# A change to a kernel

A Trainium2 kernel in Tile. Each change is traced through the code before it is run; then its result is given, and at the end why.

## The inputs

From the reference program:

~~~python
D_MODEL = 2048
BATCH = 1
SEQ = 512
DEPTH = 1
CHUNK = 64
D_MIX = D_MODEL
D_HGRN = D_MIX // 2
HGRN_HEAD_DIM = 128
HGRN_HEADS = D_HGRN // HGRN_HEAD_DIM
D_SSM = D_MIX - D_HGRN
SSM_HEAD_DIM = 64
SSM_HEADS = D_SSM // SSM_HEAD_DIM
SSM_GROUPS = 4
SSM_HPG = SSM_HEADS // SSM_GROUPS
SSM_STATE = 128
SSM_CONV = 4
SSM_CONV_DIM = D_SSM + 2 * SSM_GROUPS * SSM_STATE
D_IN_PROJ = 4 * D_HGRN + D_SSM + SSM_CONV_DIM + SSM_HEADS
D_FF = 5632
FFN_CONV = 3
N_MOD = 6
EPS = 1e-6
DT_MIN = 1e-3
DT_MAX = 1e-1
A_MIN = 1.0
A_MAX = 16.0
kernel_name = 'hybrid_hgrn2_ssd_convffn_adaln'
_first_inputs = setup_inputs
_narrow_inputs = setup_inputs
~~~

The reference program's inputs, by name, type and shape:

~~~text
x: float32 [1, 512, 2048]
c: float32 [1, 2048]
w_mod: float32 [1, 2048, 12288]
b_mod: float32 [1, 12288]
norm1_w: float32 [1, 2048]
w_in: float32 [1, 2048, 7184]
hgrn_lb: float32 [2, 1024]
hgrn_gnorm_w: float32 [1, 1024]
ssd_conv_w: float32 [1, 4, 2048]
ssd_conv_b: float32 [1, 2048]
ssd_dt_bias: float32 [1, 16]
ssd_a_log: float32 [1, 16]
ssd_d: float32 [1, 16]
ssd_norm_w: float32 [1, 1024]
w_out: float32 [1, 2048, 2048]
norm2_w: float32 [1, 2048]
ffn_w_up: float32 [1, 2048, 11264]
ffn_conv_w: float32 [1, 3, 11264]
ffn_conv_b: float32 [1, 11264]
ffn_w_down: float32 [1, 5632, 2048]
final_norm_w: float32 [2048]
~~~

## The kernel

This version passes the check below. Parts that the changes do not touch are left out, as marked.

~~~python
from contextlib import ExitStack
import concourse.bass as bass
from concourse import mybir
from concourse._compat import with_exitstack
from concourse.masks import make_identity
F32 = mybir.dt.float32
F32R = mybir.dt.float32r
I8 = mybir.dt.int8
AF = mybir.ActivationFunctionType
ALU = mybir.AluOpType
PSUM = bass.MemoryType.PSUM
P = 128
S = 512
NT = S // P
D = 2048
KT = D // P
DH = 1024
HEADS = 8
GROUPS = 4
HPG = 4
HD = 64
DFF = 5632
NF = DFF // P
EPS = 1e-6
C_Q, C_F, C_V, C_G, C_Z, C_X, C_B, C_C, C_DT = 0, 1024, 2048, 3072, 4096, 5120, 6144, 6656, 7168
SEGMENTS = ((0, 0, 2), (1, 0, 4), (0, 2, 6), (1, 4, 8), (0, 6, 12), (1, 8, 16), (0, 12, 16))
LEVELS = (1, 2, 4, 8, 16, 32, 64)
@with_exitstack
def hybrid_block_kernel(
# ... lines 30 to 34 left out
):
# ... lines 36 to 38 left out
    wmod, win, wout, wup, wdn = w_mod[0], w_in[0], w_out[0], ffn_w_up[0], ffn_w_down[0]
    cst = ctx.enter_context(tc.tile_pool(name="cst", bufs=1))
    big = ctx.enter_context(tc.tile_pool(name="big", bufs=15))
    wst = ctx.enter_context(tc.tile_pool(name="wst", bufs=3))
    modp = ctx.enter_context(tc.tile_pool(name="modp", bufs=3))
    tmp = ctx.enter_context(tc.tile_pool(name="tmp", bufs=10))
    sml = ctx.enter_context(tc.tile_pool(name="sml", bufs=3))
    psa = ctx.enter_context(tc.tile_pool(name="psa", bufs=6, space=PSUM))
    psm = ctx.enter_context(tc.tile_pool(name="psm", bufs=2, space=PSUM))
    uid = [0]
    def nm(s):
        uid[0] += 1
        return f"{s}_{uid[0]}"
    def E(dtype=F32, name="e"):
        return big.tile([P, 2048], dtype, tag="e", name=nm(name))
    def T(name="t", dtype=F32):
        return tmp.tile([P, 512], dtype, tag="t", name=nm(name))
    def ACC(name="acc"):
        return psa.tile([P, 512], F32, tag="acc", name=nm(name))
    def MIS(name="mis"):
        return psm.tile([P, 512], F32, tag="mis", name=nm(name))
    def SM(cols, name="s"):
        return sml.tile([P, cols], F32, tag=f"s{cols}", name=nm(name))
    def CT(shape, name, dtype=F32):
        return cst.tile(shape, dtype, tag=name, name=name)
    V, A, G, PE = nc.vector, nc.scalar, nc.gpsimd, nc.tensor
    def bc(ap, shape):
        return ap.unsqueeze(len(ap.shape)).broadcast_to(shape)
    ident = CT([P, P], "ident")
# ... lines 68 to 74 left out
    V.tensor_copy(out=tri64, in_=tri)
# ... lines 76 to 81 left out
    V.tensor_copy(out=l1m[0:64, 0:64], in_=suf[0:64, 0:64])
    V.tensor_scalar(out=l1m[64:128, 64:128], in0=tri[64:128, 64:128], scalar1=-1.0, scalar2=None, op0=ALU.mult)
# ... lines 84 to 86 left out
    one8 = tmp.tile([P, 256], I8, tag="t", name="one8")
    V.memset(one8, 1)
    for h in LEVELS:
        nb = P // (2 * h)
        m = CT([P, 256], f"lm{h}", I8)
        G.affine_select(out=m, in_=one8, pattern=[[0, 4], [-2 * h, nb], [0, h]], base=0,
                        channel_multiplier=1, compare_op=ALU.is_ge, fill=0.0)
        G.affine_select(out=m, in_=m, pattern=[[0, 4], [2 * h, nb], [0, h]], base=h - 1,
                        channel_multiplier=-1, compare_op=ALU.is_ge, fill=0.0)
        lmask[h] = m
    def vec_t(parts, name):
        rows = T(name + "r")
        n = sum(k for _, k in parts)
        r = 0
        for ap, k in parts:
            nc.scalar.dma_start(out=rows[r:r + k, 0:P], in_=ap)
            r += k
        ps = MIS()
        PE.transpose(out=ps[:, 0:n], in_=rows[0:n, 0:P], identity=ident[0:n, 0:n])
        t = CT([P, n], name)
        V.tensor_copy(out=t, in_=ps[:, 0:n])
        return t
    def r1(ap):
        return ap.rearrange("o (r p) -> (o r) p", p=P)
    def r2(ap):
        return ap.rearrange("o w (r p) -> (o w r) p", p=P)
    cT = vec_t([(r1(c), KT)], "cT")
    csig = SM(KT)
    A.activation(out=csig, in_=cT, func=AF.Sigmoid)
    V.tensor_tensor(out=cT, in0=cT, in1=csig, op=ALU.mult)
    p1 = vec_t([(r1(b_mod), 96), (r1(norm1_w), 16), (r1(norm2_w), 16)], "p1")
    bT, n1T, n2T = p1[:, 0:96], p1[:, 96:112], p1[:, 112:128]
    p2 = vec_t([(r1(hgrn_gnorm_w), 8), (r1(ssd_norm_w), 8), (r2(ssd_conv_w), 64), (r1(ssd_conv_b), 16),
                (hgrn_lb.rearrange("l (r p) -> (l r) p", p=P), 16)], "p2")
    gnT, snT, cwT, cbT = p2[:, 0:8], p2[:, 8:16], p2[:, 16:80], p2[:, 80:96]
    lb0, lb1 = p2[:, 96:104], p2[:, 104:112]
    lmx = SM(8)
    V.tensor_tensor(out=lmx, in0=lb0, in1=lb1, op=ALU.max)
    lbT, omlT = CT([P, 8], "lbT"), CT([P, 8], "omlT")
    le0, le1 = SM(8), SM(8)
    V.tensor_tensor(out=le0, in0=lb0, in1=lmx, op=ALU.subtract)
    V.tensor_tensor(out=le1, in0=lb1, in1=lmx, op=ALU.subtract)
    A.activation(out=le0, in_=le0, func=AF.Exp)
    A.activation(out=le1, in_=le1, func=AF.Exp)
    V.tensor_tensor(out=le1, in0=le1, in1=le0, op=ALU.add)
    V.reciprocal(out=le1, in_=le1)
    V.tensor_tensor(out=lbT, in0=le0, in1=le1, op=ALU.mult)
    V.tensor_scalar(out=omlT, in0=lbT, scalar1=-1.0, scalar2=1.0, op0=ALU.mult, op1=ALU.add)
    dtb = CT([16, 1], "dtb")
    nc.scalar.dma_start(out=dtb, in_=ssd_dt_bias.rearrange("o h -> h o"))
    an = CT([16, 1], "an")
    nc.scalar.dma_start(out=an, in_=ssd_a_log.rearrange("o h -> h o"))
    A.activation(out=an, in_=an, func=AF.Exp)
    V.tensor_scalar(out=an, in0=an, scalar1=-1.0, scalar2=None, op0=ALU.mult)
    dskip = CT([P, 16], "dskip")
    nc.scalar.dma_start(out=dskip, in_=ssd_d[0].partition_broadcast(P))
    def wchunk(dram, k0, nk, pieces):
        raw = wst.tile([P, 2, 512], F32, tag="raw", name=nm("raw"))
        hi = wst.tile([P, 2, 512], F32R, tag="hi", name=nm("whi"), bufs=2)
        lo = wst.tile([P, 2, 512], F32R, tag="lo", name=nm("wlo"), bufs=2)
        o = w = 0
        parts = []
        for c0, n in pieces:
            nc.sync.dma_start(
                out=raw[:, 0:nk, o:o + n],
                in_=dram[k0 * P:(k0 + nk) * P, c0:c0 + n].rearrange("(k p) n -> p k n", p=P))
            if n < P:
                shp = [P, nk, P // n, n]
                parts.append((hi[:, 0:nk, o:o + P].rearrange("p k (r n) -> p k r n", n=n),
                              lo[:, 0:nk, o:o + P].rearrange("p k (r n) -> p k r n", n=n),
                              raw[:, 0:nk, o:o + n].unsqueeze(2).broadcast_to(shp)))
            else:
                w = o + n
            o += n
        if w:
            parts.insert(0, (hi[:, 0:nk, 0:w], lo[:, 0:nk, 0:w], raw[:, 0:nk, 0:w]))
        with tc.high_priority(offset=600):
            for h_, l_, r_ in parts:
                A.copy(out=h_, in_=r_)
                V.tensor_tensor(out=l_, in0=r_, in1=h_.bitcast(F32), op=ALU.subtract)
        return hi, lo
    def mm3(ps, lh, ll, rh, rl, first, last):
        PE.matmul(out=ps, lhsT=lh, rhs=rh, start=first, stop=False)
        PE.matmul(out=ps, lhsT=lh, rhs=rl, start=False, stop=False)
        PE.matmul(out=ps, lhsT=ll, rhs=rh, start=False, stop=last)
    def mod_acc(u):
        acc = modp.tile([P, 512], F32, tag="macc", name=nm("macc"), bufs=2)[:, 0:256]
        for q in range(4):
            m = modp.tile([P, 4, 256], F32, tag="m", name=nm("m"))
            nc.sync.dma_start(out=m, in_=wmod[q * 512:(q + 1) * 512, u * 256:(u + 1) * 256].rearrange(
                "(k p) n -> p k n", p=P))
            for k in range(4):
                kt = 4 * q + k
                if kt == 0:
                    V.tensor_scalar(out=acc, in0=m[:, k, :], scalar1=cT[:, kt:kt + 1], scalar2=None, op0=ALU.mult)
                else:
                    V.scalar_tensor_tensor(out=acc, in0=m[:, k, :], scalar=cT[:, kt:kt + 1], in1=acc,
                                           op0=ALU.mult, op1=ALU.add)
        return acc
    modT = CT([P, 64], "modT")
    MCOL = {0: 0, 1: 16, 3: 32, 4: 48}
    def mod_col(part, j2):
        acc = mod_acc(part * 8 + j2)
        ps = MIS()
        for i in range(2):
            PE.matmul(out=ps[:, i:i + 1], lhsT=acc[:, i * P:(i + 1) * P], rhs=ones[:, 0:1], start=True, stop=True)
        k = 2 * j2
        o = MCOL[part] + k
        V.tensor_tensor(out=modT[:, o:o + 2], in0=ps[:, 0:2], in1=bT[:, part * 16 + k:part * 16 + k + 2], op=ALU.add)
        if part in (1, 4):
            nT = n1T if part == 1 else n2T
            V.scalar_tensor_tensor(out=modT[:, o:o + 2], in0=modT[:, o:o + 2], scalar=1.0, in1=nT[:, k:k + 2],
                                   op0=ALU.add, op1=ALU.mult)
    def mod_pair(j2):
        acc = modp.tile([P, 512], F32, tag="macc", name=nm("macc"), bufs=2)
        for q in range(8):
            m = modp.tile([P, 2, 512], F32, tag="m", name=nm("m"))
            for i, part in enumerate((1, 0)):
                c0 = part * D + j2 * 256
                nc.sync.dma_start(out=m[:, :, i * 256:(i + 1) * 256],
                                  in_=wmod[q * 256:(q + 1) * 256, c0:c0 + 256].rearrange("(k p) n -> p k n", p=P))
            for k in range(2):
                kt = 2 * q + k
                if kt == 0:
                    V.tensor_scalar(out=acc, in0=m[:, k, :], scalar1=cT[:, kt:kt + 1], scalar2=None, op0=ALU.mult)
                else:
                    V.scalar_tensor_tensor(out=acc, in0=m[:, k, :], scalar=cT[:, kt:kt + 1], in1=acc,
                                           op0=ALU.mult, op1=ALU.add)
        ps = MIS()
        for i in range(4):
            PE.matmul(out=ps[:, i:i + 1], lhsT=acc[:, i * P:(i + 1) * P], rhs=ones[:, 0:1], start=True, stop=True)
        k = 2 * j2
        V.tensor_tensor(out=modT[:, 16 + k:18 + k], in0=ps[:, 0:2], in1=bT[:, 16 + k:18 + k], op=ALU.add)
        V.scalar_tensor_tensor(out=modT[:, 16 + k:18 + k], in0=modT[:, 16 + k:18 + k], scalar=1.0,
                               in1=n1T[:, k:k + 2], op0=ALU.add, op1=ALU.mult)
        V.tensor_tensor(out=modT[:, k:k + 2], in0=ps[:, 2:4], in1=bT[:, k:k + 2], op=ALU.add)
    gates = {}
    def gate_tile(part):
        g = modp.tile([P, 2048], F32, tag="gate", name=nm("gate"), bufs=1)
        nc.scalar.dma_start(out=g, in_=b_mod[0, part * D:(part + 1) * D].partition_broadcast(P))
        gates[part] = g
    def mod_row(part, j2):
        acc = mod_acc(part * 8 + j2)
        ps = MIS()
        PE.matmul(out=ps[:, 0:256], lhsT=ones, rhs=acc, start=True, stop=True)
        g = gates[part][:, j2 * 256:(j2 + 1) * 256]
        V.tensor_tensor(out=g, in0=g, in1=ps[:, 0:256], op=ALU.add)
    def rstd_of(ssq, n, width):
        ms = SM(n, "ms")
        V.tensor_scalar(out=ms, in0=ssq, scalar1=1.0 / width, scalar2=EPS, op0=ALU.mult, op1=ALU.add)
        r = SM(n, "rstd")
        G.tensor_tensor(out=r, in0=ms, in1=expo[:, 0:n], op=ALU.pow)
        return r
    def rstd_bcast(rs):
        ps = MIS()
        for t in range(NT):
            PE.matmul(out=ps[:, t * P:(t + 1) * P], lhsT=rs[:, t:t + 1].broadcast_to([P, P]), rhs=ident,
                      start=True, stop=True)
        b = T("rstdb")
        A.copy(out=b, in_=ps)
        return b
    def transposed_one(src, dst, q, t, evac):
        ps = MIS()
        for j in range(4):
            PE.transpose(out=ps[:, j * P:(j + 1) * P], in_=src[:, (4 * q + j) * P:(4 * q + j + 1) * P], identity=ident)
        o = dst.rearrange("p (j s) -> p j s", j=4)[:, :, t * P:(t + 1) * P]
        i = ps.rearrange("p (j s) -> p j s", j=4)
        if evac % 2:
            A.copy(out=o, in_=i)
        else:
            V.tensor_copy(out=o, in_=i)
    def transposed(src_tiles, dst, q, evac):
        for t in range(NT):
            transposed_one(src_tiles[t], dst, q, t, t + evac)
    def modulate(src, kt, rb, a, sh, hi, lo):
        t = T("hm")
        V.scalar_tensor_tensor(out=t, in0=src, scalar=a, in1=rb, op0=ALU.mult, op1=ALU.mult)
        A.activation(out=hi, in_=t, func=AF.Identity, bias=sh)
        V.scalar_tensor_tensor(out=lo, in0=t, scalar=sh, in1=hi.bitcast(F32), op0=ALU.add, op1=ALU.subtract)
    xs_ = []
    for t in range(NT):
        xt = E(name="x")
        nc.sync.dma_start(out=xt, in_=xd[t * P:(t + 1) * P, :])
        xs_.append(xt)
    xT = [E(name="xT") for _ in range(4)]
    for t in range(NT):
        pq = SM(4, "pq")
        for j in range(4):
            junk = T("junk")
            A.activation(out=junk, in_=xs_[t][:, j * 512:(j + 1) * 512], func=AF.Square, accum_out=pq[:, j:j + 1])
        sq = SM(1, "sq")
        V.tensor_reduce(out=sq, in_=pq, op=ALU.add, axis=mybir.AxisListType.X)
        r = rstd_of(sq, 1, D)
        V.tensor_scalar(out=xs_[t], in0=xs_[t], scalar1=r, scalar2=None, op0=ALU.mult)
        for q in range(4):
            transposed_one(xs_[t], xT[q], q, t, q + t)
    hhi = [None] * KT
    hlo = [None] * KT
    htiles = {}
    def h_slot(kt):
        q, j = divmod(kt, 4)
        if j == 0:
            htiles[q] = (E(F32R, "hhi"), E(F32R, "hlo"))
        hi, lo = htiles[q]
        hhi[kt], hlo[kt] = hi[:, j * 512:(j + 1) * 512], lo[:, j * 512:(j + 1) * 512]
    def make_h1(kt):
        h_slot(kt)
        t = T("hm")
        src = xT[kt // 4][:, (kt % 4) * 512:(kt % 4 + 1) * 512]
        A.activation(out=t, in_=src, func=AF.Identity, scale=modT[:, 16 + kt:17 + kt], bias=modT[:, kt:kt + 1])
        A.copy(out=hhi[kt], in_=t)
        V.tensor_tensor(out=hlo[kt], in0=t, in1=hhi[kt].bitcast(F32), op=ALU.subtract)
    def make_h2(kt, src, rb):
        h_slot(kt)
        modulate(src, kt, rb, modT[:, 48 + kt:49 + kt], modT[:, 32 + kt:33 + kt], hhi[kt], hlo[kt])
    ytile = []
    def yv(t):
        return ytile[t // 2].rearrange("p (t f) -> p t f", t=2)[:, t % 2, :]
    xbc = {}
    def ssd_block(ps, g, which):
        ch = {0: 2 * g, 1: 2 * g + 1, 2: 8 + g, 3: 12 + g}[which]
        y = T("cy")
        A.activation(out=y, in_=ps, func=AF.Identity, scale=cwT[:, 48 + ch:49 + ch], bias=cbT[:, ch:ch + 1])
        for k in (1, 2, 3):
            V.scalar_tensor_tensor(out=y[:, k:], in0=ps[:, :S - k], scalar=cwT[:, (3 - k) * 16 + ch:(3 - k) * 16 + ch + 1],
                                   in1=y[:, k:], op0=ALU.mult, op1=ALU.add)
        sg = T("csg")
        A.activation(out=sg, in_=y, func=AF.Sigmoid)
        V.tensor_tensor(out=xbc[g][:, which, :], in0=y, in1=sg, op=ALU.mult)
# ... lines 316 to 318 left out
    e3 = CT([P, 3, 64], "e3")
    def ssd_dt(ps):
        n = 16
        xb, r, e, z, z2, p = (T(s) for s in ("xb", "re", "en", "zz", "z2", "pp"))
        xb, r, e, z, z2, p = (t[0:n, :] for t in (xb, r, e, z, z2, p))
        A.activation(out=xb, in_=ps[0:n, :], func=AF.Identity, bias=dtb)
        V.scalar_tensor_tensor(out=e, in0=xb, scalar=-1.0, in1=xb, op0=ALU.mult, op1=ALU.min)
        A.activation(out=e, in_=e, func=AF.Exp)
        V.tensor_scalar(out=z, in0=e, scalar1=2.0, scalar2=None, op0=ALU.add)
        V.reciprocal(out=z, in_=z)
        V.tensor_tensor(out=z, in0=z, in1=e, op=ALU.mult)
        V.tensor_tensor(out=z2, in0=z, in1=z, op=ALU.mult)
        V.tensor_scalar(out=p, in0=z2, scalar1=1.0 / 19, scalar2=None, op0=ALU.mult)
        for k in (17, 15, 13, 11, 9, 7, 5, 3):
            V.scalar_tensor_tensor(out=p, in0=p, scalar=1.0 / k, in1=z2, op0=ALU.add, op1=ALU.mult)
        V.scalar_tensor_tensor(out=p, in0=p, scalar=1.0, in1=z, op0=ALU.add, op1=ALU.mult)
        V.tensor_scalar(out=r, in0=xb, scalar1=0.0, scalar2=None, op0=ALU.max)
        V.scalar_tensor_tensor(out=r, in0=p, scalar=2.0, in1=r, op0=ALU.mult, op1=ALU.add)
        V.tensor_scalar(out=xb, in0=r, scalar1=an, scalar2=None, op0=ALU.mult)
        pt = MIS()
        for t in range(NT):
            PE.transpose(out=pt[:, t * 16:(t + 1) * 16], in_=r[:, t * P:(t + 1) * P], identity=ident[0:16, 0:16])
            PE.transpose(out=pt[:, 64 + t * 16:64 + (t + 1) * 16], in_=xb[:, t * P:(t + 1) * P], identity=ident[0:16, 0:16])
        V.tensor_copy(out=dtt, in_=pt[:, 0:64])
        V.tensor_copy(out=dta, in_=pt[:, 64:128])
        pc = MIS()
        for i, m in enumerate((tri, suf, ones, tri64, l1m)):
            PE.matmul(out=pc[:, i * 64:(i + 1) * 64], lhsT=m, rhs=dta, start=True, stop=True)
        A.activation(out=e3.rearrange("p a b -> p (a b)"), in_=pc[:, 0:192], func=AF.Exp)
        V.tensor_scalar(out=negb[:, :, :, 0].rearrange("p h c -> p c h"),
                        in0=pc[:, 192:256].rearrange("p (c h) -> p c h", h=16),
                        scalar1=-1.0, scalar2=None, op0=ALU.mult)
        V.tensor_copy(out=negb[:, :, :, 1].rearrange("p h c -> p c h"),
                      in_=pc[:, 256:320].rearrange("p (c h) -> p c h", h=16))
    def ssd_mix(g):
# ... lines 354 to 357 left out
        dt3 = dtt.rearrange("p (c h) -> p c h", h=16)
        hs = slice(4 * g, 4 * g + 4)
        if not ytile:
            ytile.extend([E(name="y"), E(name="y")])
        ea = E(name="xdt")
        xdt = ea[:, 0:1024].rearrange("p (c f) -> p c f", c=4)
        xdec = ea[:, 1024:2048].rearrange("p (c f) -> p c f", c=4)
        bt = T("bt").rearrange("p (c n) -> p c n", c=4)
        cbm = T("cbm").rearrange("p (c t) -> p c t", c=4)
        mt = E(name="mm").rearrange("p (h c t) -> p h c t", h=4, c=4)
        for cp in range(2):
            ps = MIS()
            for cc in range(2):
# ... lines 371 to 385 left out
        ps = MIS()
        for t in range(NT):
            PE.transpose(out=ps[:, t * P:(t + 1) * P], in_=xb[:, 2, t * P:(t + 1) * P], identity=ident)
        A.copy(out=bt, in_=ps.rearrange("p (c f) -> p c f", c=4))
        ps = MIS()
# ... lines 391 to 393 left out
        V.tensor_tensor(out=cbm, in0=ps.rearrange("p (c t) -> p c t", c=4),
                        in1=tri.unsqueeze(1).broadcast_to([P, 4, P]), op=ALU.mult)
        for h in range(4):
            hh = 4 * g + h
            ps = MIS()
            for cch in range(4):
                PE.matmul(out=ps[:, cch * P:(cch + 1) * P],
                          lhsT=dta[:, cch * 16 + hh:cch * 16 + hh + 1].broadcast_to([P, P]), rhs=tri64,
                          start=True, stop=True)
            m = mt[:, h, :, :].rearrange("p c (b t) -> p (c b) t", b=2)
            V.tensor_tensor(out=m, in0=ps.rearrange("p (a t) -> p a t", a=8),
                            in1=bc(negb[:, hh, :, :].rearrange("p c b -> p (c b)"), [P, 8, 64]), op=ALU.add)
            mf = mt[:, h, :, :].rearrange("p c t -> p (c t)")
            V.tensor_scalar(out=mf, in0=mf, scalar1=0.0, scalar2=None, op0=ALU.min)
            A.activation(out=mf, in_=mf, func=AF.Exp)
            V.tensor_tensor(out=mf, in0=mf, in1=cbm.rearrange("p c t -> p (c t)"), op=ALU.mult)
        hprev = None
        for cch in range(4):
            ps = MIS()
            for h in range(4):
                PE.matmul(out=ps[:, h * HD:(h + 1) * HD], lhsT=mt[:, h, cch, :],
                          rhs=xdt[:, cch, h * HD:(h + 1) * HD], start=True, stop=True)
            if cch > 0:
                PE.matmul(out=ps[:, 256:512], lhsT=xb[:, 3, cch * P:(cch + 1) * P], rhs=hprev, start=True, stop=True)
            yo = yv(cch)[:, g * 256:(g + 1) * 256]
            if cch > 0:
# ... lines 420 to 438 left out
    vtiles = {}
    orstd = CT([P, 8, 4], "orstd")
    def ov(t):
        return otile[t // 2].rearrange("p (t f) -> p t f", t=2)[:, t % 2, :]
    def hgrn_f(ps, h):
        f, k = T("F"), T("K")
        A.activation(out=f, in_=ps, func=AF.Sigmoid)
        V.tensor_scalar(out=f, in0=f, scalar1=omlT[:, h:h + 1], scalar2=lbT[:, h:h + 1], op0=ALU.mult, op1=ALU.add)
        A.activation(out=k, in_=ps, func=AF.Sigmoid, scale=-1.0)
        V.tensor_scalar(out=k, in0=k, scalar1=omlT[:, h:h + 1], scalar2=None, op0=ALU.mult)
        return f, k
    def hgrn_q(ps):
        q = T("q")
        A.activation(out=q, in_=ps, func=AF.Sigmoid)
        V.tensor_tensor(out=q, in0=q, in1=ps, op=ALU.mult)
        return q
    def hgrn_mix(h, f, k, q):
        vt = vtiles[h // 4].rearrange("p (c n) -> p c n", c=4)[:, :, (h % 4) * P:(h % 4 + 1) * P]
        att = T("att")
        ps = MIS()
        for cch in range(4):
            sl = slice(cch * P, (cch + 1) * P)
            PE.matmul(out=ps[:, sl], lhsT=k[:, sl], rhs=q[:, sl], start=True, stop=True)
        V.tensor_tensor(out=att.rearrange("p (c t) -> p c t", c=4), in0=ps.rearrange("p (c t) -> p c t", c=4),
                        in1=ident.unsqueeze(1).broadcast_to([P, 4, P]), op=ALU.mult)
        qd = T("Q")
        V.tensor_tensor(out=qd, in0=q, in1=f, op=ALU.mult)
        tt = T("T")
        tcur, toff = f, 0
        for lv in LEVELS:
            nb = S // (2 * lv)
            ps = MIS()
            npc = P // (2 * lv)
# ... lines 472 to 477 left out
            V.copy_predicated(out=av, mask=lmask[lv].rearrange("p (b j) -> p b j", j=lv),
                              data=ps[:, 0:256].rearrange("p (b j) -> p b j", j=lv))
            tv = tcur.rearrange("p (b two) -> p b two", two=2)
            V.tensor_tensor(out=qv[:, :, 1, :], in0=qv[:, :, 1, :], in1=bc(tv[:, :, 0], [P, nb, lv]), op=ALU.mult)
            V.tensor_tensor(out=kv[:, :, 0, :], in0=kv[:, :, 0, :], in1=bc(tv[:, :, 1], [P, nb, lv]), op=ALU.mult)
            tn = tt[:, toff:toff + nb]
            toff += nb
            V.tensor_tensor(out=tn, in0=tv[:, :, 0], in1=tv[:, :, 1], op=ALU.mult)
            tcur = tn
        kt_ = T("Kt")
        ps = MIS()
        for cch in range(4):
            PE.transpose(out=ps[:, cch * P:(cch + 1) * P], in_=k[:, cch * P:(cch + 1) * P], identity=ident)
        A.copy(out=kt_, in_=ps)
        po = MIS()
        st = None
        for cch in range(4):
# ... lines 495 to 509 left out
        for cch in range(4):
# ... lines 511 to 515 left out
        V.tensor_copy(out=orstd[:, h, :], in_=r)
    def feat_group(pieces, blocks, chunk_src=win, kts=range(0, KT, 2), accs=None, span=(0, KT)):
        accs = accs or [ACC() for _ in blocks]
        for k0 in kts:
            hi, lo = wchunk(chunk_src, k0, 2, pieces)
            for kk in range(2):
                kt = k0 + kk
                for a_, b_ in zip(accs, blocks):
                    lh, ll = hi[:, kk, b_], lo[:, kk, b_]
                    mm3(a_, lh, ll, hhi[kt], hlo[kt], kt == span[0], kt == span[1] - 1)
        return accs
    def tok_group(dram, c0, lhi, llo, order):
        accs = [ACC() for _ in range(NT)]
        n = len(order)
        for i in range(0, n, 2):
            hi, lo = wchunk(dram, order[i], 2, [(c0, 512)])
            for kk in range(2):
                kt = order[i] + kk
                for t in range(NT):
                    ts = slice(t * P, (t + 1) * P)
                    mm3(accs[t], lhi[kt][:, ts], llo[kt][:, ts], hi[:, kk, :], lo[:, kk, :],
                        i + kk == 0, i + kk == n - 1)
        return accs
    def bl(i):
        return slice(i * P, (i + 1) * P)
    sets = {
        0: [([(C_X, 256), (C_B, P), (C_C, P)], [(0, 0), (0, 1), (0, 2), (0, 3)]),
            ([(C_X + 256, 256)], [(1, 0), (1, 1)])],
        1: [([(C_X + 512, 256), (C_B + 2 * P, P), (C_C + 2 * P, P)], [(2, 0), (2, 1), (2, 2), (2, 3)]),
            ([(C_B + P, P), (C_C + P, P)], [(1, 2), (1, 3)])],
    }
    for g in range(3):
        xbc[g] = E(name="xbc").rearrange("p (b s) -> p b s", b=4)
    seen = set()
    have = 0
    for st, k0, k1 in SEGMENTS:
        accs = [[ACC() for _ in b] for _, b in sets[st]]
        for ka in range(k0, k1, 2):
            if ka == have:
                mod_pair(ka // 2)
                make_h1(ka)
                make_h1(ka + 1)
                have += 2
            for (pieces, blocks), ac in zip(sets[st], accs):
                feat_group(pieces, [bl(i) for i in range(len(blocks))], kts=[ka], accs=ac, span=(k0, k1))
        for (_, blocks), ac in zip(sets[st], accs):
            for (g, w), a_ in zip(blocks, ac):
                d_ = xbc[g][:, w, :]
                if st not in seen:
                    A.copy(out=d_, in_=a_)
                else:
                    V.tensor_tensor(out=d_, in0=d_, in1=a_, op=ALU.add)
                if k1 == KT:
                    ssd_block(d_, g, w)
        seen.add(st)
    gate_tile(2)
    todo = [(2, j) for j in range(8)] + [(4, j) for j in range(8)] + [(3, j) for j in range(8)]
    def background(n):
        for _ in range(n):
            if todo:
                part, j = todo.pop(0)
                (mod_row if part in (2, 5) else mod_col)(part, j)
    accs = feat_group([(C_DT, 16)], [bl(0)])
    ssd_dt(accs[0])
    accs = feat_group([(C_X + 768, 256), (C_B + 3 * P, P), (C_C + 3 * P, P)], [bl(i) for i in range(4)])
    ssd_mix(0)
    xbc[3] = E(name="xbc").rearrange("p (b s) -> p b s", b=4)
    for i in range(4):
        ssd_block(accs[i], 3, i)
    background(1)
    ssd_mix(1)
    pend = [lambda: ssd_mix(2), lambda: ssd_mix(3)]
    def flush(n=99):
        while pend and n:
            pend.pop(0)()
            n -= 1
    otile.extend([E(name="o"), E(name="o")])
    for grp in range(2):
        accs = tok_group(win, C_V + 512 * grp, hhi, hlo, list(range(KT)))
        vt = E(name="v")
        vtiles[grp] = vt
        for t in range(NT):
            A.copy(out=vt[:, t * 512:(t + 1) * 512], in_=accs[t])
        flush(1)
        background(2)
        for pr in range(2):
            h0 = 4 * grp + 2 * pr
            accs = feat_group([(C_F + P * h0, 256), (C_Q + P * h0, 256)], [bl(i) for i in range(4)])
            fk = [hgrn_f(accs[i], h0 + i) for i in range(2)]
            q = [hgrn_q(accs[2 + i]) for i in range(2)]
            for i in range(2):
                pend.append(lambda h=h0 + i, a=fk[i], b=q[i]: hgrn_mix(h, a[0], a[1], b))
            flush()
            background(2)
    for j in range(2):
        accs = tok_group(win, C_Z + 512 * j, hhi, hlo, list(range(KT)))
        ysq = SM(8, "ysq")
        for t in range(NT):
# ... lines 614 to 622 left out
        for t in range(NT):
            yo = yv(t)[:, j * 512:(j + 1) * 512]
            for i in range(2):
                V.tensor_scalar(out=yo[:, i * 256:(i + 1) * 256], in0=yo[:, i * 256:(i + 1) * 256],
                                scalar1=r[:, 2 * t + i:2 * t + i + 1], scalar2=None, op0=ALU.mult)
        background(2)
    for j in range(2):
        accs = tok_group(win, C_G + 512 * j, hhi, hlo, list(range(KT)))
        for t in range(NT):
            sg = T("gs")
# ... lines 633 to 642 left out
    def make_mix(kt):
        q, j = divmod(kt, 4)
        if q not in mt_:
            mt_[q] = (E(F32R, "mhi"), E(F32R, "mlo"))
        hi, lo = mt_[q][0][:, j * 512:(j + 1) * 512], mt_[q][1][:, j * 512:(j + 1) * 512]
        mhi[kt], mlo[kt] = hi, lo
        src, col, w = (ov, kt, gnT[:, kt:kt + 1]) if kt < 8 else (yv, kt - 8, snT[:, kt - 8:kt - 7])
        ps = MIS()
        for t in range(NT):
            PE.transpose(out=ps[:, t * P:(t + 1) * P], in_=src(t)[:, col * P:(col + 1) * P], identity=ident)
        A.activation(out=hi, in_=ps, func=AF.Copy, scale=w)
        V.scalar_tensor_tensor(out=lo, in0=ps, scalar=w, in1=hi.bitcast(F32), op0=ALU.mult, op1=ALU.subtract)
# ... lines 655 to 662 left out
    x1T = []
    ssq2 = CT([P, 4, 4], "ssq2")
    for q in range(4):
        accs = tok_group(wout, q * 512, mhi, mlo, order)
        cs = slice(q * 512, (q + 1) * 512)
        for t in range(NT):
            m = T("g1")
            V.tensor_tensor(out=m, in0=accs[t], in1=gates[2][:, cs], op=ALU.mult)
            V.tensor_tensor(out=x1[t][:, cs], in0=x1[t][:, cs], in1=m, op=ALU.add)
            A.activation(out=m, in_=x1[t][:, cs], func=AF.Square, accum_out=ssq2[:, t, q:q + 1])
        x1T.append(E(name="x1T"))
        transposed(x1, x1T[q], q, q)
        background(2)
    background(99)
    ssqs = SM(4, "ssq")
    V.tensor_reduce(out=ssqs, in_=ssq2, op=ALU.add, axis=mybir.AxisListType.X)
# ... lines 679 to 685 left out
        rows = T("fr")
        nc.scalar.dma_start(out=rows[0:2 * NF, 0:P], in_=fw[i * 2 * NF:(i + 1) * 2 * NF, :])
        ps = MIS()
        PE.transpose(out=ps[:, 0:2 * NF], in_=rows[0:2 * NF, 0:P], identity=ident[0:2 * NF, 0:2 * NF])
        V.tensor_copy(out=fcw[:, i * 2 * NF:(i + 1) * 2 * NF], in_=ps[:, 0:2 * NF])
    rows = T("fr")
    nc.scalar.dma_start(out=rows[0:2 * NF, 0:P], in_=r1(ffn_conv_b))
    ps = MIS()
    PE.transpose(out=ps[:, 0:2 * NF], in_=rows[0:2 * NF, 0:P], identity=ident[0:2 * NF, 0:2 * NF])
    V.tensor_copy(out=fcb, in_=ps[:, 0:2 * NF])
    gate_tile(5)
    todo.extend((5, j) for j in range(8))
    ahi, alo = [None] * NF, [None] * NF
    def conv3(ps, ch):
        y = T("fy")
        A.activation(out=y, in_=ps, func=AF.Identity, scale=fcw[:, 4 * NF + ch:4 * NF + ch + 1], bias=fcb[:, ch:ch + 1])
        V.scalar_tensor_tensor(out=y[:, 1:], in0=ps[:, :S - 1], scalar=fcw[:, 2 * NF + ch:2 * NF + ch + 1], in1=y[:, 1:],
                               op0=ALU.mult, op1=ALU.add)
        V.scalar_tensor_tensor(out=y[:, 2:], in0=ps[:, :S - 2], scalar=fcw[:, ch:ch + 1], in1=y[:, 2:],
                               op0=ALU.mult, op1=ALU.add)
        return y
    def up(u):
        f0 = 2 * u
        accs = feat_group([(f0 * P, 256), (DFF + f0 * P, 256)], [bl(0), bl(2), bl(1), bl(3)], chunk_src=wup)
        unit = E(F32R, "act")
        for i in range(2):
            f = f0 + i
            yg = conv3(accs[2 * i], f)
            yv_ = conv3(accs[2 * i + 1], NF + f)
            A.activation(out=yg, in_=yg, func=AF.Silu)
            V.tensor_tensor(out=yg, in0=yg, in1=yv_, op=ALU.mult)
            ahi[f], alo[f] = unit[:, i * 512:(i + 1) * 512], unit[:, 1024 + i * 512:1024 + (i + 1) * 512]
            A.copy(out=ahi[f], in_=yg)
            V.tensor_tensor(out=alo[f], in0=yg, in1=ahi[f].bitcast(F32), op=ALU.subtract)
    ssq3 = CT([P, 4, 4], "ssq3")
    def down(p, last):
        for q in range(4):
            accs = tok_group(wdn, q * 512, ahi, alo, list(range(4 * p, 4 * p + 4)))
            cs = slice(q * 512, (q + 1) * 512)
            for t in range(NT):
                m = T("g2")
                V.tensor_tensor(out=m, in0=accs[t], in1=gates[5][:, cs], op=ALU.mult)
                V.tensor_tensor(out=x1[t][:, cs], in0=x1[t][:, cs], in1=m, op=ALU.add)
                if last:
                    A.activation(out=m, in_=x1[t][:, cs], func=AF.Square, accum_out=ssq3[:, t, q:q + 1])
    NP = NF // 4
# ... lines 732 to 746 left out
    V.tensor_reduce(out=ssqs, in_=ssq3, op=ALU.add, axis=mybir.AxisListType.X)
# ... lines 748 to 754 left out
_INS = ['x', 'c', 'w_mod', 'b_mod', 'norm1_w', 'w_in', 'hgrn_lb', 'hgrn_gnorm_w', 'ssd_conv_w', 'ssd_conv_b',
        'ssd_dt_bias', 'ssd_a_log', 'ssd_d', 'ssd_norm_w', 'w_out', 'norm2_w', 'ffn_w_up', 'ffn_conv_w',
        'ffn_conv_b', 'ffn_w_down', 'final_norm_w']
_OUTS = [((1, 512, 2048), 'float32')]
def kernel(**inputs):
# ... lines 760 to 765 left out
    for name in _INS:
        a = _np.ascontiguousarray(inputs[name])
        arrays[f"in_{name}_dram"] = a
        args.append(nc.dram_tensor(f"in_{name}_dram", a.shape, mybir.dt.from_np(a.dtype), kind="ExternalInput").ap())
    for i, (shape, dtype) in enumerate(_OUTS):
        import numpy as np
        args.append(nc.dram_tensor(f"out_{i}_dram", shape, mybir.dt.from_np(np.dtype(dtype)), kind="ExternalOutput").ap())
# ... lines 773 to 777 left out
~~~

## The check

Each version is built for the chip and then run in the instruction-level simulator with its race detector on. The run must end, and the outputs must be finite and agree with the reference within bounds. A version can fail by a data race, a semaphore race, a deadlock, NaN or inf, wrong values, a read of memory that it has not written, or a refusal by the build. The simulator fills memory that was never written with NaN and refuses most reads of bytes that still belong to an earlier tile. Tile gives a tile its slot at its first write; tiles of one tag take their slots in the order in which the code first writes them, while other ready work may be reordered; a deadlock over slots is found when the kernel is built. The race detector takes semaphore waits and drains, with what follows from them, as order. Queue order serves between TensorE's matmuls and transposes, except in the row-tile case below; on another engine it does not order a compute instruction's write after an earlier compute instruction's read, whatever the distance. It also counts as data races, when nothing orders them, two engines on one PSUM bank and 32-partition quadrant, reads included; two matmuls from different row tiles of one tiling mode into one bank and quadrant; and two Pool instructions in which different Q7 cores both read or both write the same 16 partitions, the cores being counted from each operand's start partition. A wait on an engine's compute instruction covers its earlier compute instructions. Most reads of SBUF or PSUM bytes last written under another tensor's name are refused, padding included.

## Change 1, to the kernel above

~~~diff
--- before.py
+++ after.py
@@ -23,7 +23,8 @@
 NF = DFF // P
 EPS = 1e-6
 C_Q, C_F, C_V, C_G, C_Z, C_X, C_B, C_C, C_DT = 0, 1024, 2048, 3072, 4096, 5120, 6144, 6656, 7168
-SEGMENTS = ((0, 0, 2), (1, 0, 4), (0, 2, 6), (1, 4, 8), (0, 6, 12), (1, 8, 16), (0, 12, 16))
+SEGMENTS = ((0, 0, 2), (1, 0, 2), (2, 0, 4), (1, 2, 6), (0, 2, 8), (2, 4, 10), (1, 6, 12), (0, 8, 16), (2, 10, 16),
+            (1, 12, 16))
 LEVELS = (1, 2, 4, 8, 16, 32, 64)
 @with_exitstack
 def hybrid_block_kernel(
@@ -39,8 +40,8 @@
     wmod, win, wout, wup, wdn = w_mod[0], w_in[0], w_out[0], ffn_w_up[0], ffn_w_down[0]
     cst = ctx.enter_context(tc.tile_pool(name="cst", bufs=1))
     big = ctx.enter_context(tc.tile_pool(name="big", bufs=15))
-    wst = ctx.enter_context(tc.tile_pool(name="wst", bufs=3))
-    modp = ctx.enter_context(tc.tile_pool(name="modp", bufs=3))
+    wst = ctx.enter_context(tc.tile_pool(name="wst", bufs=6))
+    modp = ctx.enter_context(tc.tile_pool(name="modp", bufs=2))
     tmp = ctx.enter_context(tc.tile_pool(name="tmp", bufs=10))
     sml = ctx.enter_context(tc.tile_pool(name="sml", bufs=3))
     psa = ctx.enter_context(tc.tile_pool(name="psa", bufs=6, space=PSUM))
@@ -49,8 +50,8 @@
     def nm(s):
         uid[0] += 1
         return f"{s}_{uid[0]}"
-    def E(dtype=F32, name="e"):
-        return big.tile([P, 2048], dtype, tag="e", name=nm(name))
+    def E(dtype=F32, name="e", tag="e"):
+        return big.tile([P, 2048], dtype, tag=tag, name=nm(name), bufs={"e": 12, "y": 2, "a": 1}[tag])
     def T(name="t", dtype=F32):
         return tmp.tile([P, 512], dtype, tag="t", name=nm(name))
     def ACC(name="acc"):
@@ -94,12 +95,12 @@
         G.affine_select(out=m, in_=m, pattern=[[0, 4], [2 * h, nb], [0, h]], base=h - 1,
                         channel_multiplier=-1, compare_op=ALU.is_ge, fill=0.0)
         lmask[h] = m
-    def vec_t(parts, name):
+    def vec_t(parts, name, q=nc.gpsimd):
         rows = T(name + "r")
         n = sum(k for _, k in parts)
         r = 0
         for ap, k in parts:
-            nc.scalar.dma_start(out=rows[r:r + k, 0:P], in_=ap)
+            q.dma_start(out=rows[r:r + k, 0:P], in_=ap)
             r += k
         ps = MIS()
         PE.transpose(out=ps[:, 0:n], in_=rows[0:n, 0:P], identity=ident[0:n, 0:n])
@@ -110,36 +111,10 @@
         return ap.rearrange("o (r p) -> (o r) p", p=P)
     def r2(ap):
         return ap.rearrange("o w (r p) -> (o w r) p", p=P)
-    cT = vec_t([(r1(c), KT)], "cT")
+    cT = vec_t([(r1(c), KT)], "cT", nc.scalar)
     csig = SM(KT)
     A.activation(out=csig, in_=cT, func=AF.Sigmoid)
     V.tensor_tensor(out=cT, in0=cT, in1=csig, op=ALU.mult)
-    p1 = vec_t([(r1(b_mod), 96), (r1(norm1_w), 16), (r1(norm2_w), 16)], "p1")
-    bT, n1T, n2T = p1[:, 0:96], p1[:, 96:112], p1[:, 112:128]
-    p2 = vec_t([(r1(hgrn_gnorm_w), 8), (r1(ssd_norm_w), 8), (r2(ssd_conv_w), 64), (r1(ssd_conv_b), 16),
-                (hgrn_lb.rearrange("l (r p) -> (l r) p", p=P), 16)], "p2")
-    gnT, snT, cwT, cbT = p2[:, 0:8], p2[:, 8:16], p2[:, 16:80], p2[:, 80:96]
-    lb0, lb1 = p2[:, 96:104], p2[:, 104:112]
-    lmx = SM(8)
-    V.tensor_tensor(out=lmx, in0=lb0, in1=lb1, op=ALU.max)
-    lbT, omlT = CT([P, 8], "lbT"), CT([P, 8], "omlT")
-    le0, le1 = SM(8), SM(8)
-    V.tensor_tensor(out=le0, in0=lb0, in1=lmx, op=ALU.subtract)
-    V.tensor_tensor(out=le1, in0=lb1, in1=lmx, op=ALU.subtract)
-    A.activation(out=le0, in_=le0, func=AF.Exp)
-    A.activation(out=le1, in_=le1, func=AF.Exp)
-    V.tensor_tensor(out=le1, in0=le1, in1=le0, op=ALU.add)
-    V.reciprocal(out=le1, in_=le1)
-    V.tensor_tensor(out=lbT, in0=le0, in1=le1, op=ALU.mult)
-    V.tensor_scalar(out=omlT, in0=lbT, scalar1=-1.0, scalar2=1.0, op0=ALU.mult, op1=ALU.add)
-    dtb = CT([16, 1], "dtb")
-    nc.scalar.dma_start(out=dtb, in_=ssd_dt_bias.rearrange("o h -> h o"))
-    an = CT([16, 1], "an")
-    nc.scalar.dma_start(out=an, in_=ssd_a_log.rearrange("o h -> h o"))
-    A.activation(out=an, in_=an, func=AF.Exp)
-    V.tensor_scalar(out=an, in0=an, scalar1=-1.0, scalar2=None, op0=ALU.mult)
-    dskip = CT([P, 16], "dskip")
-    nc.scalar.dma_start(out=dskip, in_=ssd_d[0].partition_broadcast(P))
     def wchunk(dram, k0, nk, pieces):
         raw = wst.tile([P, 2, 512], F32, tag="raw", name=nm("raw"))
         hi = wst.tile([P, 2, 512], F32R, tag="hi", name=nm("whi"), bufs=2)
@@ -170,9 +145,9 @@
         PE.matmul(out=ps, lhsT=lh, rhs=rl, start=False, stop=False)
         PE.matmul(out=ps, lhsT=ll, rhs=rh, start=False, stop=last)
     def mod_acc(u):
-        acc = modp.tile([P, 512], F32, tag="macc", name=nm("macc"), bufs=2)[:, 0:256]
+        acc = modp.tile([P, 512], F32, tag="macc", name=nm("macc"))[:, 0:256]
         for q in range(4):
-            m = modp.tile([P, 4, 256], F32, tag="m", name=nm("m"))
+            m = wst.tile([P, 4, 256], F32, tag="raw", name=nm("m"))
             nc.sync.dma_start(out=m, in_=wmod[q * 512:(q + 1) * 512, u * 256:(u + 1) * 256].rearrange(
                 "(k p) n -> p k n", p=P))
             for k in range(4):
@@ -198,9 +173,9 @@
             V.scalar_tensor_tensor(out=modT[:, o:o + 2], in0=modT[:, o:o + 2], scalar=1.0, in1=nT[:, k:k + 2],
                                    op0=ALU.add, op1=ALU.mult)
     def mod_pair(j2):
-        acc = modp.tile([P, 512], F32, tag="macc", name=nm("macc"), bufs=2)
+        acc = modp.tile([P, 512], F32, tag="macc", name=nm("macc"))
         for q in range(8):
-            m = modp.tile([P, 2, 512], F32, tag="m", name=nm("m"))
+            m = wst.tile([P, 2, 512], F32, tag="raw", name=nm("m"))
             for i, part in enumerate((1, 0)):
                 c0 = part * D + j2 * 256
                 nc.sync.dma_start(out=m[:, :, i * 256:(i + 1) * 256],
@@ -212,6 +187,7 @@
                 else:
                     V.scalar_tensor_tensor(out=acc, in0=m[:, k, :], scalar=cT[:, kt:kt + 1], in1=acc,
                                            op0=ALU.mult, op1=ALU.add)
+            yield
         ps = MIS()
         for i in range(4):
             PE.matmul(out=ps[:, i:i + 1], lhsT=acc[:, i * P:(i + 1) * P], rhs=ones[:, 0:1], start=True, stop=True)
@@ -220,6 +196,8 @@
         V.scalar_tensor_tensor(out=modT[:, 16 + k:18 + k], in0=modT[:, 16 + k:18 + k], scalar=1.0,
                                in1=n1T[:, k:k + 2], op0=ALU.add, op1=ALU.mult)
         V.tensor_tensor(out=modT[:, k:k + 2], in0=ps[:, 2:4], in1=bT[:, k:k + 2], op=ALU.add)
+        make_h1(k)
+        make_h1(k + 1)
     gates = {}
     def gate_tile(part):
         g = modp.tile([P, 2048], F32, tag="gate", name=nm("gate"), bufs=1)
@@ -268,7 +246,7 @@
         xt = E(name="x")
         nc.sync.dma_start(out=xt, in_=xd[t * P:(t + 1) * P, :])
         xs_.append(xt)
-    xT = [E(name="xT") for _ in range(4)]
+    xT = [E(name="xT", tag="a" if q == 3 else "e") for q in range(4)]
     for t in range(NT):
         pq = SM(4, "pq")
         for j in range(4):
@@ -280,6 +258,32 @@
         V.tensor_scalar(out=xs_[t], in0=xs_[t], scalar1=r, scalar2=None, op0=ALU.mult)
         for q in range(4):
             transposed_one(xs_[t], xT[q], q, t, q + t)
+    p1 = vec_t([(r1(b_mod), 96), (r1(norm1_w), 16), (r1(norm2_w), 16)], "p1")
+    bT, n1T, n2T = p1[:, 0:96], p1[:, 96:112], p1[:, 112:128]
+    p2 = vec_t([(r1(hgrn_gnorm_w), 8), (r1(ssd_norm_w), 8), (r2(ssd_conv_w), 64), (r1(ssd_conv_b), 16),
+                (hgrn_lb.rearrange("l (r p) -> (l r) p", p=P), 16)], "p2")
+    gnT, snT, cwT, cbT = p2[:, 0:8], p2[:, 8:16], p2[:, 16:80], p2[:, 80:96]
+    lb0, lb1 = p2[:, 96:104], p2[:, 104:112]
+    lmx = SM(8)
+    V.tensor_tensor(out=lmx, in0=lb0, in1=lb1, op=ALU.max)
+    lbT, omlT = CT([P, 8], "lbT"), CT([P, 8], "omlT")
+    le0, le1 = SM(8), SM(8)
+    V.tensor_tensor(out=le0, in0=lb0, in1=lmx, op=ALU.subtract)
+    V.tensor_tensor(out=le1, in0=lb1, in1=lmx, op=ALU.subtract)
+    A.activation(out=le0, in_=le0, func=AF.Exp)
+    A.activation(out=le1, in_=le1, func=AF.Exp)
+    V.tensor_tensor(out=le1, in0=le1, in1=le0, op=ALU.add)
+    V.reciprocal(out=le1, in_=le1)
+    V.tensor_tensor(out=lbT, in0=le0, in1=le1, op=ALU.mult)
+    V.tensor_scalar(out=omlT, in0=lbT, scalar1=-1.0, scalar2=1.0, op0=ALU.mult, op1=ALU.add)
+    dtb = CT([16, 1], "dtb")
+    nc.gpsimd.dma_start(out=dtb, in_=ssd_dt_bias.rearrange("o h -> h o"))
+    an = CT([16, 1], "an")
+    nc.gpsimd.dma_start(out=an, in_=ssd_a_log.rearrange("o h -> h o"))
+    A.activation(out=an, in_=an, func=AF.Exp)
+    V.tensor_scalar(out=an, in0=an, scalar1=-1.0, scalar2=None, op0=ALU.mult)
+    dskip = CT([P, 16], "dskip")
+    nc.gpsimd.dma_start(out=dskip, in_=ssd_d[0].partition_broadcast(P))
     hhi = [None] * KT
     hlo = [None] * KT
     htiles = {}
@@ -358,13 +362,13 @@
         dt3 = dtt.rearrange("p (c h) -> p c h", h=16)
         hs = slice(4 * g, 4 * g + 4)
         if not ytile:
-            ytile.extend([E(name="y"), E(name="y")])
-        ea = E(name="xdt")
+            ytile.extend([E(name="y", tag="y"), E(name="y", tag="y")])
+        ea = E(name="xdt", tag="a")
         xdt = ea[:, 0:1024].rearrange("p (c f) -> p c f", c=4)
         xdec = ea[:, 1024:2048].rearrange("p (c f) -> p c f", c=4)
         bt = T("bt").rearrange("p (c n) -> p c n", c=4)
         cbm = T("cbm").rearrange("p (c t) -> p c t", c=4)
-        mt = E(name="mm").rearrange("p (h c t) -> p h c t", h=4, c=4)
+        mt = [T("mm").rearrange("p (c t) -> p c t", c=4) for _ in range(4)]
         for cp in range(2):
             ps = MIS()
             for cc in range(2):
@@ -400,10 +404,10 @@
                 PE.matmul(out=ps[:, cch * P:(cch + 1) * P],
                           lhsT=dta[:, cch * 16 + hh:cch * 16 + hh + 1].broadcast_to([P, P]), rhs=tri64,
                           start=True, stop=True)
-            m = mt[:, h, :, :].rearrange("p c (b t) -> p (c b) t", b=2)
+            m = mt[h].rearrange("p c (b t) -> p (c b) t", b=2)
             V.tensor_tensor(out=m, in0=ps.rearrange("p (a t) -> p a t", a=8),
                             in1=bc(negb[:, hh, :, :].rearrange("p c b -> p (c b)"), [P, 8, 64]), op=ALU.add)
-            mf = mt[:, h, :, :].rearrange("p c t -> p (c t)")
+            mf = mt[h].rearrange("p c t -> p (c t)")
             V.tensor_scalar(out=mf, in0=mf, scalar1=0.0, scalar2=None, op0=ALU.min)
             A.activation(out=mf, in_=mf, func=AF.Exp)
             V.tensor_tensor(out=mf, in0=mf, in1=cbm.rearrange("p c t -> p (c t)"), op=ALU.mult)
@@ -411,7 +415,7 @@
         for cch in range(4):
             ps = MIS()
             for h in range(4):
-                PE.matmul(out=ps[:, h * HD:(h + 1) * HD], lhsT=mt[:, h, cch, :],
+                PE.matmul(out=ps[:, h * HD:(h + 1) * HD], lhsT=mt[h][:, cch, :],
                           rhs=xdt[:, cch, h * HD:(h + 1) * HD], start=True, stop=True)
             if cch > 0:
                 PE.matmul(out=ps[:, 256:512], lhsT=xb[:, 3, cch * P:(cch + 1) * P], rhs=hprev, start=True, stop=True)
@@ -440,13 +444,11 @@
     orstd = CT([P, 8, 4], "orstd")
     def ov(t):
         return otile[t // 2].rearrange("p (t f) -> p t f", t=2)[:, t % 2, :]
-    def hgrn_f(ps, h):
-        f, k = T("F"), T("K")
+    def hgrn_f(ps, h, f, k):
         A.activation(out=f, in_=ps, func=AF.Sigmoid)
         V.tensor_scalar(out=f, in0=f, scalar1=omlT[:, h:h + 1], scalar2=lbT[:, h:h + 1], op0=ALU.mult, op1=ALU.add)
         A.activation(out=k, in_=ps, func=AF.Sigmoid, scale=-1.0)
         V.tensor_scalar(out=k, in0=k, scalar1=omlT[:, h:h + 1], scalar2=None, op0=ALU.mult)
-        return f, k
     def hgrn_q(ps):
         q = T("q")
         A.activation(out=q, in_=ps, func=AF.Sigmoid)
@@ -461,10 +463,9 @@
             PE.matmul(out=ps[:, sl], lhsT=k[:, sl], rhs=q[:, sl], start=True, stop=True)
         V.tensor_tensor(out=att.rearrange("p (c t) -> p c t", c=4), in0=ps.rearrange("p (c t) -> p c t", c=4),
                         in1=ident.unsqueeze(1).broadcast_to([P, 4, P]), op=ALU.mult)
-        qd = T("Q")
+        qd = q
         V.tensor_tensor(out=qd, in0=q, in1=f, op=ALU.mult)
-        tt = T("T")
-        tcur, toff = f, 0
+        tcur = f
         for lv in LEVELS:
             nb = S // (2 * lv)
             ps = MIS()
@@ -480,10 +481,8 @@
             tv = tcur.rearrange("p (b two) -> p b two", two=2)
             V.tensor_tensor(out=qv[:, :, 1, :], in0=qv[:, :, 1, :], in1=bc(tv[:, :, 0], [P, nb, lv]), op=ALU.mult)
             V.tensor_tensor(out=kv[:, :, 0, :], in0=kv[:, :, 0, :], in1=bc(tv[:, :, 1], [P, nb, lv]), op=ALU.mult)
-            tn = tt[:, toff:toff + nb]
-            toff += nb
-            V.tensor_tensor(out=tn, in0=tv[:, :, 0], in1=tv[:, :, 1], op=ALU.mult)
-            tcur = tn
+            V.tensor_tensor(out=tv[:, :, 0], in0=tv[:, :, 0], in1=tv[:, :, 1], op=ALU.mult)
+            tcur = tv[:, :, 0]
         kt_ = T("Kt")
         ps = MIS()
         for cch in range(4):
@@ -543,48 +542,47 @@
             ([(C_X + 256, 256)], [(1, 0), (1, 1)])],
         1: [([(C_X + 512, 256), (C_B + 2 * P, P), (C_C + 2 * P, P)], [(2, 0), (2, 1), (2, 2), (2, 3)]),
             ([(C_B + P, P), (C_C + P, P)], [(1, 2), (1, 3)])],
+        2: [([(C_X + 768, 256), (C_B + 3 * P, P), (C_C + 3 * P, P)], [(3, 0), (3, 1), (3, 2), (3, 3)]),
+            ([(C_DT, 16)], [None])],
     }
-    for g in range(3):
+    for g in range(4):
         xbc[g] = E(name="xbc").rearrange("p (b s) -> p b s", b=4)
+    dtraw = T("dtraw")[0:16, :]
+    steps = [(p, q) for p in range(8) for q in range(9)]
+    gens = [mod_pair(p) for p in range(8)]
+    def advance(p, q=8):
+        while steps and steps[0] <= (p, q):
+            next(gens[steps.pop(0)[0]], None)
     seen = set()
-    have = 0
+    n_piece = 0
     for st, k0, k1 in SEGMENTS:
         accs = [[ACC() for _ in b] for _, b in sets[st]]
         for ka in range(k0, k1, 2):
-            if ka == have:
-                mod_pair(ka // 2)
-                make_h1(ka)
-                make_h1(ka + 1)
-                have += 2
+            advance(ka // 2)
             for (pieces, blocks), ac in zip(sets[st], accs):
                 feat_group(pieces, [bl(i) for i in range(len(blocks))], kts=[ka], accs=ac, span=(k0, k1))
+            n_piece += 1
+            tgt = n_piece * 3
+            advance(*divmod(9 + tgt, 9))
         for (_, blocks), ac in zip(sets[st], accs):
-            for (g, w), a_ in zip(blocks, ac):
-                d_ = xbc[g][:, w, :]
+            for b_, a_ in zip(blocks, ac):
+                src, d_ = (a_[0:16, :], dtraw) if b_ is None else (a_, xbc[b_[0]][:, b_[1], :])
                 if st not in seen:
-                    A.copy(out=d_, in_=a_)
+                    A.copy(out=d_, in_=src)
                 else:
-                    V.tensor_tensor(out=d_, in0=d_, in1=a_, op=ALU.add)
-                if k1 == KT:
-                    ssd_block(d_, g, w)
+                    V.tensor_tensor(out=d_, in0=d_, in1=src, op=ALU.add)
+                if k1 == KT and b_ is not None:
+                    ssd_block(d_, *b_)
+        if k1 == KT and st == 2:
+            ssd_dt(dtraw)
         seen.add(st)
-    gate_tile(2)
     todo = [(2, j) for j in range(8)] + [(4, j) for j in range(8)] + [(3, j) for j in range(8)]
     def background(n):
         for _ in range(n):
             if todo:
                 part, j = todo.pop(0)
                 (mod_row if part in (2, 5) else mod_col)(part, j)
-    accs = feat_group([(C_DT, 16)], [bl(0)])
-    ssd_dt(accs[0])
-    accs = feat_group([(C_X + 768, 256), (C_B + 3 * P, P), (C_C + 3 * P, P)], [bl(i) for i in range(4)])
-    ssd_mix(0)
-    xbc[3] = E(name="xbc").rearrange("p (b s) -> p b s", b=4)
-    for i in range(4):
-        ssd_block(accs[i], 3, i)
-    background(1)
-    ssd_mix(1)
-    pend = [lambda: ssd_mix(2), lambda: ssd_mix(3)]
+    pend = [lambda g=g: ssd_mix(g) for g in (0, 2, 3, 1)]
     def flush(n=99):
         while pend and n:
             pend.pop(0)()
@@ -596,17 +594,25 @@
         vtiles[grp] = vt
         for t in range(NT):
             A.copy(out=vt[:, t * 512:(t + 1) * 512], in_=accs[t])
-        flush(1)
-        background(2)
+        if grp == 0:
+            flush()
+        else:
+            background(1)
         for pr in range(2):
             h0 = 4 * grp + 2 * pr
             accs = feat_group([(C_F + P * h0, 256), (C_Q + P * h0, 256)], [bl(i) for i in range(4)])
-            fk = [hgrn_f(accs[i], h0 + i) for i in range(2)]
+            fkt = E(name="FK", tag="a").rearrange("p (a s) -> p a s", a=4)
+            fk = [(fkt[:, 2 * i, :], fkt[:, 2 * i + 1, :]) for i in range(2)]
+            for i in range(2):
+                hgrn_f(accs[i], h0 + i, *fk[i])
             q = [hgrn_q(accs[2 + i]) for i in range(2)]
             for i in range(2):
                 pend.append(lambda h=h0 + i, a=fk[i], b=q[i]: hgrn_mix(h, a[0], a[1], b))
             flush()
-            background(2)
+            if grp + pr > 0:
+                if not gates:
+                    gate_tile(2)
+                background(2)
     for j in range(2):
         accs = tok_group(win, C_Z + 512 * j, hhi, hlo, list(range(KT)))
         ysq = SM(8, "ysq")
@@ -625,7 +631,7 @@
             for i in range(2):
                 V.tensor_scalar(out=yo[:, i * 256:(i + 1) * 256], in0=yo[:, i * 256:(i + 1) * 256],
                                 scalar1=r[:, 2 * t + i:2 * t + i + 1], scalar2=None, op0=ALU.mult)
-        background(2)
+        background(1)
     for j in range(2):
         accs = tok_group(win, C_G + 512 * j, hhi, hlo, list(range(KT)))
         for t in range(NT):
@@ -670,7 +676,7 @@
             V.tensor_tensor(out=m, in0=accs[t], in1=gates[2][:, cs], op=ALU.mult)
             V.tensor_tensor(out=x1[t][:, cs], in0=x1[t][:, cs], in1=m, op=ALU.add)
             A.activation(out=m, in_=x1[t][:, cs], func=AF.Square, accum_out=ssq2[:, t, q:q + 1])
-        x1T.append(E(name="x1T"))
+        x1T.append(E(name="x1T", tag=("y", "y", "a", "e")[q]))
         transposed(x1, x1T[q], q, q)
         background(2)
     background(99)
@@ -707,7 +713,7 @@
     def up(u):
         f0 = 2 * u
         accs = feat_group([(f0 * P, 256), (DFF + f0 * P, 256)], [bl(0), bl(2), bl(1), bl(3)], chunk_src=wup)
-        unit = E(F32R, "act")
+        unit = E(F32R, "act", tag=("y", "y", "a")[u % 3])
         for i in range(2):
             f = f0 + i
             yg = conv3(accs[2 * i], f)
~~~

### Trace

1. The hunks, in order.
- SEGMENTS: a third set, new k-ranges.
- Pools: `wst` 3→6, `modp` 3→2; `E` splits `big` into tags e (12), y (2), a (1).
- `vec_t`: DMA queue defaults to GpSimd; p1, p2, dtb, an, dskip move below the x loop.
- `mod_acc`, `mod_pair`: `m` moves to tag "raw"; `mod_pair` becomes a generator and calls `make_h1`.
- `xT[3]` goes to tag a.
- `ssd_mix`: `ytile` to y, `ea` to a, `mt` becomes four "t" tiles.
- `hgrn_f` writes views of `fkt` (tag a); `hgrn_mix` works in place on `q` and `f`.
- Segment loop: `xbc[0..3]`, `dtraw` (tag t), `advance`; `ssd_dt(dtraw)`.
- `ssd_mix` order (0, 2, 3, 1), flushed after the first V group; `gate_tile(2)` and `background` move.
- `x1T` tags (y, y, a, e); `unit` tags (y, y, a).

2. SBUF space. `big` keeps 12+2+1 = 15 slots of 8 KiB. Raw goes from 3 to 6 slots of 4 KiB (+12 KiB); tag "m" with 3 slots of 4 KiB disappears (−12 KiB). `macc` stays at 2, `gate` at 1. The total does not move.

3. Segment coverage. Set 0: 0-2, 2-8, 8-16. Set 1: 0-2, 2-6, 6-12, 12-16. Set 2: 0-4, 4-10, 10-16. Each set covers 0 to 16 once. Accumulators per segment are 6, 6 and 5, against `psa` bufs=6. The DT accumulator is written on 128 partitions through the broadcast `hi[:, 0:nk, o:o + P]`, so `a_[0:16, :]` holds data.

4. Is `hhi[kt]` made before use? `advance(ka // 2)` runs all steps up to (p, 8); step 8 is the ninth `next`, which runs the tail with `make_h1`. The look-ahead target is step index 9+3n after piece n: pair p ends at index 9p+8, reached when n ≥ 3p. Cumulative pieces per segment: 1, 2, 4, 6, 9, 12, 15, 19, 22, 24. Pair 1 is forced at `ka=2` of segment 3 (piece 4). Pair 2 ends by piece 6, pair 4 at piece 12, pair 6 at piece 18. Pair 7 is forced at `ka=14` of segment 8, before piece 19. Every `hhi` exists when read. `h_slot` allocates hi/lo at kt 0, 4, 8, 12: start, piece 6 at the latest, piece 12, piece 18.

5. Tag e, 12 slots, in order of first write, with last readers.
- x0..x3: 4 tiles, dead after their transposes. xT0..xT2: live until `make_h1` of kt 3, 7, 11.
- h0 hi, lo (pair 0). Live without x: 3+2 = 5.
- After segment 1: `xbc[0]`, `xbc[1]` → 7. After segment 2: `xbc[2]` → 8. Pair 1 frees xT0 → 7. After segment 3: `xbc[3]` → 8.
- Pair 2: h1 → 10. Pair 3 (piece 9) frees xT1 → 9. Pair 4: h2 → 11. Pair 5 (piece 15) frees xT2 → 10. Pair 6: h3 → 12.
The loop itself fits: 8 h tiles and 4 xbc tiles fill the tag exactly at its end.

6. What comes next on tag e? The printed order is `otile.extend(...)` (no write yet), then `accs = tok_group(win, C_V + 512 * grp, ...)`, `vt = E(name="v")`, `A.copy(out=vt[:, t * 512:(t + 1) * 512], in_=accs[t])`, and only then `flush()`. `vt` has the default tag e and is the thirteenth live tile. The h tiles are read up to the C_G groups, so only an `xbc` can yield a slot, and `xbc[g]` is last read in `ssd_mix(g)`, coded after the copy. The passing code called `ssd_mix(0)` and `ssd_mix(1)` before this point. Can `ssd_mix(0)` be scheduled ahead of the copy? Ready work may be reordered, so the question is whether `ssd_mix(0)` first-writes a tile that must follow `vt`, or needs something the copy releases.

7. Resources of `ssd_mix(0)` in the printed lines.
- `ytile`: tag y, both slots free.
- `ea`: tag a, freed when pair 7 last reads xT3.
- `bt`, `cbm`, `mt[0..3]`: tag t; `tok_group` writes no t tile.
- `MIS()`: tag mis; `tok_group` uses acc, raw, hi, lo only.
No printed line of it writes tag e or acc. So it can run before the copy and release `xbc[0]`. Parts of `ssd_mix` are left out. On the printed lines this suspicion does not become a cycle, though it leaves no margin.

8. Tag e through the HGRN phase. After all four mixes the xbc slots are free: h 8 + vt0 = 9. `otile` is written in `hgrn_mix` (left out) → 11. vt1 → 12. It fits. In `make_mix`, `mhi`/`mlo` need 8 tiles and `x1` 4: h is dead after C_G, vt after the mixes; o holds 2 until kt 0..7 are transposed. With o live, 10 slots serve 8 mix tiles; o dies without needing `x1`, and then 8+4 = 12. The tag is full again.

9. `x1T` tags. q=0, 1 take y, freed after `make_mix` reads `yv`. q=2 takes a, freed after the last `hgrn_mix`. q=3 takes e with 12 live; the mix tiles are last read in `tok_group` of q=3, which precedes `transposed(x1, x1T[3], ...)` and depends on no e write. A slot frees. Then `make_h2`: x1 4 + x1T3 1 + h 8 = 13? h3 (kt 12) is written by `modulate` from x1T[3]: `h_slot(12)` needs the 7th and 8th h tiles while x1 (4), x1T[3] (1) and h0..h2 (6) are live, which is 11. hi takes slot 12. `lo` needs a thirteenth. x1T[3] is read again by kt 13, 14, 15.

10. Does that close? `modulate` reads `src` only in its first line, into `t = T("hm")`. The four first lines for kt 12..15 need four t tiles and no e tile, and tag t has 10 slots. Once they run, x1T[3] is released and `lo` gets its slot. This needs VectorE work for kt 13..15 placed ahead of the `lo` write of kt 12, which reordering of ready work allows. The call site, lines 679 to 685, is left out. No certain cycle, a second zero-margin point.

11. Tag t, 10 slots. `dtraw` is held from segment 3 to the first line of `ssd_dt`; `ssd_dt` takes 6 more. `hgrn_mix` now holds fewer. Within limits as printed.

12. FFN units. `down(p)` reads f = 4p..4p+3, units 2p and 2p+1. Tags by u: y, y, a, y, y, a. Unit 3 (y) needs unit 0 released by `down(0)`; unit 4 needs unit 1. If the unseen loop codes `up(2)`, `up(3)` before `down(0)`, `down(0)`'s acc, raw and "t" tiles follow those of `up(3)` in tag order. The write to `ahi` of unit 3 waits for `down(0)`. `up(3)`'s accumulators are released by `conv3` alone, and its yg tiles hold t slots meanwhile (2 of 10), so `down(0)` could proceed. The passing budget was 15 − x1 4 − h 8 = 3 units as well, but any freed slot served; lines 732 to 746 decide.

13. In-place HGRN. `qd = q` overwrites `q` after the k·q matmuls read it, an edge Tile tracks. `tcur` becomes a view of stride 2, 4, … 128; output equals `in0` element for element, after the two broadcasts read it. The last `tcur` has 4 elements as before. `f` is destroyed but is not read again in printed lines.

14. Moved reads. p1 and p2 precede the first `advance`. `gate_tile(2)` runs at grp 0, pr 1, before the first `background`. The GpSimd DMAs are plain fp32 copies into SBUF. `ssd_dt` reads `dtraw[0:16]`, written by `A.copy` after segment 3.

15. Weighing. No value, operand or space fault appears. The risks are slot deadlocks at `vt` (step 7) and at `hlo` of kt 12 (step 10); both are code-order overdblock of tag e that only reordering resolves. Three tight points in one change, with unseen lines in each, leave a build deadlock as a strong alternative; the printed lines lean slightly to a pass.

Verdict before the run: it passes the check (chance of passing: 52 in 100).

### Result

The version passed the check.

## Why change 1 passed

A near version deadlocked:

~~~text
DeadlockException: Deadlock detected!
Tile gate_1407_8428 (needed by I-8429, InstDMACopy from kernel.py::204) is waiting for a slot of tag 'gate' of pool 'modp' (bufs=1); all of that tag's slots are held by gate_724_4001.
Tile xdt_537_3028 (needed by I-3040, InstTensorTensor from kernel.py::382) is waiting for a slot of tag 'a' of pool 'big' (bufs=1); all of that tag's slots are held by FK_534_3013.
Tile mis_546_3051 (needed by I-3052, InstMatmult from kernel.py::392) is waiting for a slot of tag 'mis' of pool 'psm' (bufs=2); all of that tag's slots are held by mis_544_3035, mis_545_3043.
[cut]
~~~

From that version to this one:

~~~diff
--- before.py
+++ after.py
@@ -596,5 +596,5 @@
             A.copy(out=vt[:, t * 512:(t + 1) * 512], in_=accs[t])
         if grp == 0:
-            flush(2)
+            flush()
         else:
             background(1)
~~~

The weakest place is tag 'a', cut to one slot by `bufs={"e": 12, "y": 2, "a": 1}` and shared by `ea = E(name="xdt", tag="a")` and `fkt = E(name="FK", tag="a")`. The line `flush()` under `if grp == 0` empties `pend`, so all four `ssd_mix` calls are coded before the first `fkt`. Each xdt is dead before the next user of the slot is written.

With `flush(2)`, `ssd_mix(3)` and `ssd_mix(1)` stay in `pend`. The pair loop writes `fkt` through `hgrn_f`, appends `hgrn_mix` behind them, and its `flush()` runs the two SSD mixes first. The message shows this: xdt_537_3028 waits for tag 'a', held by FK_534_3013. FK is released only by `hgrn_mix`. Its `ps = MIS()` comes after the stalled mix's mis tiles in tag order. Both mis slots are held (mis_544_3035, mis_545_3043, likely waiting on the write to xdt), so mis_546_3051 waits. The printed matmuls with `rhs=xdt[:, cch, h * HD:(h + 1) * HD]` also first-write mis tiles ordered ahead of those of `hgrn_mix`, so the cycle closes. The 'gate' line is likely a consequence.

The rule comes from the check and the message: tiles of one tag are first written in code order, and a slot frees only after its holder's last access, read or write. In the old kernel xdt sat on tag e with 15 slots, and f and k were t tiles. The build finds such a cycle, so no program reaches a chip.

The trace in hindsight. Step 7 decided it: `ssd_mix(0)` writes no e or acc tile, so `vt` gets a slot. The trace never tested xdt against FK on tag 'a', the point the near version broke; step 6 quoted `flush()` only for tag e.

Step 4 is false in one point: pair 1 is not forced at piece 4. The look-ahead after piece 3 reaches step index 18, past the end of pair 1 at index 17. Every `hhi` still exists when read.

Steps 7, 8, 10, 11 and 12 rested on left-out lines. The pass settles the excess over tag e's 12 slots at `vt` and `hlo` of kt 12 and the `unit` tags: none deadlocks.

To carry over. When a change moves two kinds of tile onto a tag with one slot, list that tag's tiles in code order, deferred calls in a queue such as `pend` included. Check that each holder's last access needs no tile of another tag that is ordered behind the next user of the slot.
